# A change to a kernel

A Trainium2 kernel in raw Bass. Each change is traced through the code before it is run; then its result is given, and at the end why.

## The inputs

From the reference program:

~~~python
D_MODEL = 1024
BATCH = 1
SEQ = 1024
DEPTH = 1
DEC_BATCH = 8
DEC_SEQ = 8
PAST_LEN = 8192
PAGE_SIZE = 128
RET_HEADS = 4
RET_HD = 128
RET_W = RET_HEADS * RET_HD
RET_CHUNK = 128
RET_GN_EPS = 1e-5
ROPE_BASE = 10000.0
RWKV_HEADS = 8
RWKV_HD = 64
RWKV_W = RWKV_HEADS * RWKV_HD
DECAY_LORA = 64
AAA_LORA = 64
GATE_LORA = 128
RWKV_GN_EPS = 64e-5
RWKV_IN_W = 3 * RWKV_W + DECAY_LORA + AAA_LORA + GATE_LORA
O_GATE_A = 0
O_GATE_B = D_MODEL
O_RET = 2 * D_MODEL
O_RWKV = O_RET + 4 * RET_W
IN_W = O_RWKV + RWKV_IN_W
MEM_LEN = 256
X_HEADS = 4
X_HD = D_MODEL // X_HEADS
D_FF = 4 * D_MODEL
RMS_EPS = 1e-6
kernel_name = "retention_rwkv7_gated_hybrid_step"
_drawn_inputs = setup_inputs
def setup_inputs(seed: int = 0) -> dict:
    key = jax.random.key(seed)
    ks = iter(jax.random.split(key, 40))
    f32 = jnp.float32
    L = DEPTH
    def nrm(shape, scale):
        return jax.random.normal(next(ks), shape, f32) * scale
    def gain(shape):
        return 1.0 + nrm(shape, 0.01)
    d = {}
    d['x_prompt'] = nrm((BATCH, SEQ, D_MODEL), 1.0)
    d['x_sample'] = nrm((DEC_BATCH, DEC_SEQ, D_MODEL), 1.0)
    d['mem_prompt'] = nrm((BATCH, MEM_LEN, D_MODEL), 1.0)
    d['state_ret'] = nrm((L, DEC_BATCH, RET_HEADS, RET_HD, RET_HD), 0.1)
    d['state_wkv'] = nrm((L, DEC_BATCH, RWKV_HEADS, RWKV_HD, RWKV_HD), 0.1)
    d['state_shift'] = nrm((L, DEC_BATCH, RWKV_IN_W), 1.0)
    d['cache_mem_k'] = nrm((L, DEC_BATCH, MEM_LEN, X_HEADS, X_HD), 1.0)
    d['cache_mem_v'] = nrm((L, DEC_BATCH, MEM_LEN, X_HEADS, X_HD), 1.0)
    d['g_mix'] = gain((L, D_MODEL))
    d['w_in'] = nrm((L, D_MODEL, IN_W), D_MODEL ** -0.5)
    d['w_branch_a'] = nrm((L, RET_W, D_MODEL), RET_W ** -0.5)
    d['w_branch_b'] = nrm((L, RWKV_W, D_MODEL), RWKV_W ** -0.5)
    d['w_out'] = nrm((L, D_MODEL, D_MODEL), D_MODEL ** -0.5)
    d['mu_shift'] = jax.random.uniform(next(ks), (L, RWKV_IN_W), f32)
    d['w0'] = nrm((L, RWKV_W), 0.5) - 1.0
    d['w_decay_up'] = nrm((L, DECAY_LORA, RWKV_W), 0.1 * DECAY_LORA ** -0.5)
    d['a0'] = nrm((L, RWKV_W), 0.1)
    d['w_a_up'] = nrm((L, AAA_LORA, RWKV_W), 0.5 * AAA_LORA ** -0.5)
    d['w_g_up'] = nrm((L, GATE_LORA, RWKV_W), GATE_LORA ** -0.5)
    d['k_k'] = 0.85 + nrm((L, RWKV_W), 0.05)
    d['k_a'] = 1.0 + nrm((L, RWKV_W), 0.05)
    d['r_k'] = nrm((L, RWKV_HEADS, RWKV_HD), 0.1)
    d['lnx_g'] = gain((L, RWKV_W))
    d['lnx_b'] = nrm((L, RWKV_W), 0.01)
    d['g_cross'] = gain((L, D_MODEL))
    d['g_mem'] = gain((L, D_MODEL))
    d['w_cq'] = nrm((L, D_MODEL, D_MODEL), D_MODEL ** -0.5)
    d['w_ck'] = nrm((L, D_MODEL, D_MODEL), D_MODEL ** -0.5)
    d['w_cv'] = nrm((L, D_MODEL, D_MODEL), D_MODEL ** -0.5)
    d['w_co'] = nrm((L, D_MODEL, D_MODEL), D_MODEL ** -0.5)
    d['g_mlp'] = gain((L, D_MODEL))
    d['w_up'] = nrm((L, D_MODEL, D_FF), D_MODEL ** -0.5)
    d['w_down'] = nrm((L, D_FF, D_MODEL), D_FF ** -0.5)
    d['g_final'] = gain((D_MODEL,))
    return d
def setup_inputs(seed=0):
    import zlib
    import numpy as np
    out = dict(_drawn_inputs(seed))
    spreads = {}
    factors = {'g_mix': 3.957,
     'w_decay_up': 5.005,
     'k_k': 4.85,
     'lnx_g': 8.0,
     'lnx_b': 8.0,
     'g_cross': 8.0,
     'g_mem': 5.599,
     'g_mlp': 6.408,
     'g_final': 5.662}
    for name, (base, spread) in spreads.items():
        noise = np.random.default_rng([zlib.crc32(name.encode()), seed]).standard_normal(out[name].shape)
        drawn = base * np.exp(spread * noise) if base else spread * noise
        out[name] = jnp.asarray(drawn.astype(out[name].dtype))
    for name, factor in factors.items():
        out[name] = (out[name] * factor).astype(out[name].dtype)
    return out
~~~

## The kernel

This version passes the check below. Parts that the changes do not touch are left out, as marked.

~~~python
import math
from contextlib import ExitStack, contextmanager
import numpy as np
import concourse.bass as bass
from concourse import mybir
ALU = mybir.AluOpType
ACT = mybir.ActivationFunctionType
AX = mybir.AxisListType
F32 = mybir.dt.float32
F32R = mybir.dt.float32r
ds = bass.ds
P = 128
D = 1024
KT = D // P
SEQ = 1024
# ... lines 16 to 19 left out
CH = 364
TP = 3 * CH
RH, RHD = 4, 128
WH, WHD = 8, 64
PAIRS = WH // 2
XT = 14
LORA_T, GL_T = 12, 13
MEM = 256
XH = 4
C = 64
NB = 4
NBATCH = SEQ // (C * NB)
LEVELS = 6
SLEVELS = 3
RC = 128
DECAY_MAX = math.exp(-0.5)
RMS_EPS, RET_EPS, WKV_EPS = 1e-6, 1e-5, 64e-5
KK_SCALE = 2.0 ** 20
# ... lines 38 to 47 stand in the diff
SLOTS = S_MLP + 64
PAR = {}
# ... lines 50 to 58 left out
class Tally:
    def __init__(self, eng, sem, start=0):
        self.eng, self.sem, self.n, self.terms = eng, sem, start, []
# ... lines 62 to 66 left out
    def add(self, ins):
        ins.then_inc(self.sem, 1)
        self.n += 1
    def wait(self):
        self.eng.wait_ge(self.sem, self.value())
    @contextmanager
    def loop(self, i, trips, per):
        n0 = self.n
        self.terms.append((i, per))
        yield
        assert self.n - n0 == per, f"{self.sem}: {self.n - n0} a trip, not {per}"
        self.terms.pop()
        self.n = n0 + trips * per
def hybrid_step(nc, A):
    with ExitStack() as ctx:
        def sem(name):
            return ctx.enter_context(nc.semaphore(name))
        TB = TP * 4
        base = (nc.sbuf_base + 63) // 64 * 64
        END = nc.sbuf_usable_end
        oA = base
        oB = oA + 16 * TB
        oW = oB + 16 * TB
        oF = oW + 24576
        oE = oF + 8 * TB
        def at(name, shape, off, dt=F32):
            size = 4
            for s in shape[1:]:
                size *= s
            assert off + size <= END, (name, off, size, END)
            return nc.alloc_sbuf_tensor_at(name, shape, dt, offset=off)
        raw = at("w_raw", [P, 2, KT * P], oW)
        ws = at("w_split", [P, 2, 2, KT, P], oW + 8192, F32R)
        A_s = at("A_s", [P, KT, 2, TP], oA, F32R)
        B_s = at("B_s", [P, KT, 2, TP], oB, F32R)
        Af = at("Af", [P, KT, TP], oA)
        Bf = at("Bf", [P, KT, TP], oB)
        F = at("F", [P, KT, TP], oF)
        T0 = at("T0", [P, 4, TP], oE)
# ... lines 106 to 121 left out
        keep = at("keep", [P, TP], oB + XT * TB)
        oBt = (oB + 15 * TB + 31) // 32 * 32
# ... lines 124 to 134 left out
        ARR = at("ARR", [P, 2, NB, C], o2 + 10240)
# ... lines 136 to 138 left out
        QT = at("QT", [P, NB, C], o2 + 16384)
        ft = at("ft", [P, 4, NB, P], oE)
        WU = ft[:, 0:2, :, :].rearrange("p j c n -> p (j c) n").rearrange("p (c a) n -> p c a n", a=2)
        G0T = ft[:, 2, :, :]
        NTK = at("NTK", [P, 2, NB, P], oE + 8192)
        BKm = NTK
        Xbd = at("Xbd", [P, NB, P], oE + 12288)
# ... lines 146 to 154 stand in the diff
        Pm = at("Pm", [P, RH, RC], oE + 4096)
        qd = at("qd", [P, RH, RC], oE + 6144)
        ktok = at("ktok", [P, RH, RC], oE + 8192)
# ... lines 158 to 161 left out
        kdc = at("kdc", [P, 2, RH], oX + 4096)
# ... lines 163 to 168 stand in the diff
        qmk = at("qmk", [P, KT, NSEQ * 72], oA + 49152)
        kvc = at("kvc", [P, 2, 2, KT * MEM], oA)
# ... lines 171 to 178 left out
        ps = ctx.enter_context(nc.psum_tensor("ps", [P, 8, 512], F32))
        G = [ps[:, 3 * u:3 * u + 3, 0:CH] for u in range(2)]
        def tri(x):
            return x.rearrange("p (c n) -> p c n", c=3)
        def bank(b, *shape):
            n = int(np.prod(shape))
            v = ps[:, b, 0:n]
            if len(shape) == 2:
                v = v.rearrange("p (a n) -> p a n", a=shape[0])
            if len(shape) == 3:
                v = v.rearrange("p (a b n) -> p a b n", a=shape[0], b=shape[1])
            return v
# ... lines 191 to 193 left out
        d_w = [sem("d_w0"), sem("d_w1")]
        raw_free = sem("raw_free")
        w_taken = sem("w_taken")
        w_hi = sem("w_hi")
        w_ready = sem("w_ready")
        w_used = sem("w_used")
        g_done = sem("g_done")
        g_free = [sem("g_free0"), sem("g_free1")]
        o_dve, o_act = sem("o_dve"), sem("o_act")
        d_tab, d_mem, d_x, d_kvout = sem("d_tab"), sem("d_mem"), sem("d_x"), sem("d_kvout")
# ... lines 204 to 226 left out
            ("bm_ready", "gs_done", "gs_ready", "sn_done", "sn_ready", "so_done"))
# ... lines 228 to 234 stand in the diff
        rn_mean, rn_ctr, rn_sq, rn_var, rn_rs, rn_out = (sem(n) for n in
            ("rn_mean", "rn_ctr", "rn_sq", "rn_var", "rn_rs", "rn_out"))
# ... lines 237 to 259 stand in the diff
            pool.sem_inc(w_used, 1)
            with pool.Fori(0, SLOTS // 2) as i:
                for b in range(2):
                    pool.wait_ge(d_w[b], i * 16 + 16)
                    pool.wait_ge(w_used, i * 2 + (b + 1))
                    pool.sem_inc(w_taken, 1)
# ... lines 266 to 274 left out
        def _(pe):
            def mm(out, lhsT, rhs, start=True, stop=True, skip=False):
                return pe.matmul(out, lhsT, rhs, start=start, stop=stop, skip_group_check=skip)
            def open_slot(s):
                pe.wait_ge(w_ready, s + 1)
            def opened(mm0):
                mm0.then_inc(w_used, 1)
            def sets_empty(u):
                pe.wait_ge(g_free[0], u // 2 + 1)
                pe.wait_ge(g_free[1], u // 2 + 1)
            def unit(h, par, wpar, x, k0=0, kn=KT, xk=0, hold=None, first=True):
                pe.wait_ge(g_free[par], h + 1)
                for k in range(kn):
                    if hold is not None:
                        pe.wait_ge(hold[0], hold[1] + k + 1)
                    for n, (wp, xp) in enumerate(((0, 0), (0, 1), (1, 0))):
                        for c in range(3):
                            last = mm(G[par][:, c, :], ws[:, wpar, wp, k0 + k, :],
                                      x[:, xk + k, xp, c * CH:c * CH + CH],
                                      start=(k == 0 and n == 0), stop=(k == kn - 1 and n == 2))
                            if first and k == n == c == 0:
                                opened(last)
                last.then_inc(g_done, 1)
            def plain(s0, u0, n, x, hold=None):
                with pe.Fori(0, n // 2) as i:
                    for b in range(2):
                        open_slot(i * 2 + (s0 + b))
                        unit(i + u0 // 2, b, b, x, hold=hold)
# ... lines 303 to 323 left out
            with pe.Fori(0, 4) as i:
                for b in range(2):
# ... lines 326 to 334 left out
                    last.then_inc(g_done, 1)
# ... lines 336 to 338 left out
            wide_sum(u, 0, ones[:, :], T0[:, 1, :]).then_inc(ss_done, 1)
            hbase = 1
            plain(S_PW, u, XT, A_s, hold=(h_ready, hbase))
            u += XT
# ... lines 343 to 348 stand in the diff
                for c in range(nb):
                    mm(bank(0, 2, NB, C)[:, 0, c, :], ft[:, 1, c, :], Abuf[:, cols(c)])
# ... lines 351 to 355 left out
                for t in range(4):
# ... lines 357 to 362 stand in the diff
                    if lv > 1:
                        pe.wait_ge(lvl, lq + (lv - 1))
# ... lines 365 to 367 left out
                    if lv == 1:
# ... lines 369 to 374 stand in the diff
                            mm(bank(1, NB, C)[:, c, :], TTb[:, c, :], Xst[:, c, :])
                    pe.wait_ge(xbd_ready, lq + lv)
# ... lines 377 to 382 stand in the diff
                    last = mm(bank(4 + c // 2, 2, 2 * P)[:, c % 2, :], TTb[:, c, :],
# ... lines 384 to 386 left out
                pe.wait_ge(wu_act, q + 1)
# ... lines 388 to 394 stand in the diff
            with pe.Fori(0, PAIRS) as p:
# ... lines 396 to 406 left out
                with pe.Fori(0, NBATCH) as b:
                    pe.wait_ge(streams, p + 1)
                    q = p * 5 + b
                    lq = p * 22 + b * 5
# ... lines 411 to 428 left out
                lq = p * 22 + 20
# ... lines 430 to 451 left out
                pe.sem_inc(b_free, 1)
# ... lines 453 to 456 left out
                for c in range(3):
# ... lines 458 to 467 stand in the diff
                    last = mm(bank(0, RH, RC)[:, h, :], kst[:, h, :], F[:, h, ds(n * RC, RC)])
# ... lines 469 to 517 left out
            with pe.Fori(0, RH) as h:
                pe.wait_ge(rn_out, h + 1)
                for c in range(3):
                    last = mm(G[0][:, c, :], ones[:, :], F[:, ds(h, 1), c * CH:c * CH + CH].rearrange("p a n -> p (a n)"))
                last.then_inc(rn_mean, 1)
# ... lines 523 to 542 stand in the diff
                nonlocal u
                sets_empty(u)
                pe.wait_ge(ss_ready, n)
                wide_sum(u, 0, ones[:, :], T0[:, 1, :]).then_inc(ss_done, 1)
            rms_sum(3)
            plain(S_CQ, u, 8, B_s, hold=(h_ready, 9))
# ... lines 549 to 555 stand in the diff
                    for m in range(2):
# ... lines 557 to 619 left out
        def _(v):
            own = Tally(v, o_dve)
            def tt(out, a, b, op):
                return v.tensor_tensor(out, a, b, op)
            def tsc(out, a, s1, s2, op0, op1=None):
                return v.tensor_scalar(out, a, s1, s2, op0, op1) if op1 is not None else v.tensor_scalar(out, a, s1, None, op0)
            def stt(out, a, s, b, op0, op1):
                return v.scalar_tensor_tensor(out=out, in0=a, scalar=s, in1=b, op0=op0, op1=op1)
# ... lines 628 to 650 left out
            def rms_add(k, n0):
# ... lines 652 to 655 left out
                else:
                    v.wait_ge(sq_used, n1 + k)
                    ins = tt(T0[:, 1, :], T0[:, 1, :], T0[:, 2 + k % 2, :], ALU.add).then_inc(
# ... lines 659 to 698 left out
            def spread(dst, src, nb, cols):
                for h in range(2):
                    r = slice(64 * h, 64 * h + 64)
                    ins = v.tensor_copy(dst[r, 0:nb, 64 * h:64 * h + 64],
# ... lines 703 to 707 left out
            def dve_batch(p, b, q, lq, nb, levels, cols, strict, incl):
# ... lines 709 to 712 left out
                for k in range(2):
                    for h in range(2):
                        r = slice(64 * h, 64 * h + 64)
                        ins = tt(NTK[r, k, 0:nb, 64 * h:64 * h + 64], bank(0, 2, NB, C)[r, k, 0:nb, :],
# ... lines 717 to 730 left out
                for lv in range(1, levels):
                    v.wait_ge(x_done, lq + lv)
                    tt(Xst[:, 0:nb, :], bank(0, NB, C)[:, 0:nb, :], over(M_LV + lv, nb), ALU.mult).then_inc(xst_ready, 1)
                    v.wait_ge(y_done, lq + lv)
# ... lines 735 to 737 left out
                    v.wait_ge(lvl, lq + lv)
# ... lines 739 to 742 left out
                v.wait_ge(gq_done, q + 1)
# ... lines 744 to 750 stand in the diff
            per_pair = 14 + NBATCH * per_batch + per_sample + 3
            with v.Fori(0, PAIRS) as p, own.loop(p, PAIRS, per_pair):
# ... lines 753 to 800 left out
                for half in range(2):
                    if half:
                        v.wait_ge(sn_done, p * 2 + 1)
                    for k, src in ((0, Btok), (1, Ktok)):
                        ins = tt(BKm[:, k, :, :], src[:, 0:1, :].broadcast_to([P, NB, P]),
# ... lines 806 to 819 left out
                stt(tri(t1), G[0], -1.0 / WHD, tri(t1), ALU.mult, ALU.add).then_inc(ctr_ready, 1)
                v.wait_ge(vr_ready, p + 1)
                own.add(tt(t1, t1, t2, ALU.mult))
                own.wait()
                own.add(tsc(t1, t1, col("lg", p), col("lb", p), ALU.mult, ALU.add))
                own.wait()
                own.add(tt(t1, t1, t5, ALU.add))
# ... lines 827 to 850 stand in the diff
            v.sem_inc(r_s, 1)
# ... lines 852 to 854 left out
            with v.Fori(0, NR) as n, own.loop(n, NR, 3):
                v.wait_ge(r_oc, n + 1)
                tt(qd[:, :, :], F[:, 0:RH, ds(n * RC, RC)], qdc[:, :, :], ALU.mult).then_inc(r_qd, 1)
# ... lines 858 to 864 left out
                for h in range(RH):
                    ins = stt(Sr[:, h, :], Sr[:, h, :], cdec[h], bank(4, RH, RC)[:, h, :], ALU.mult, ALU.add)
# ... lines 867 to 879 left out
            for h in range(RH):
# ... lines 881 to 886 left out
                stt(S0r[:, h, :, :].rearrange("p s n -> p (s n)"), S0r[:, h, :, :].rearrange("p s n -> p (s n)"), sdec[h],
                    ps[:, 4:6, :].rearrange("p a n -> p (a n)"), ALU.mult, ALU.add).then_inc(rs_new, 1)
            v.wait_ge(r_oc, NR + 2)
            with v.Fori(0, RH) as h:
                Fh = F[:, ds(h, 1), :].rearrange("p a n -> p (a n)")
                v.wait_ge(rn_mean, h + 1)
                stt(tri(Fh), G[0], -1.0 / RHD, tri(Fh), ALU.mult, ALU.add).then_inc(rn_ctr, 1)
# ... lines 894 to 928 stand in the diff
            v.wait_ge(mg_s, KT)
            for k in range(KT):
                v.wait_ge(g_done, u + k + 1)
                v.wait_ge(d_xr[k % 2], 16 * (k // 2) + 16)
                tt(tri(F[:, k, :]), G[k % 2], tri(xr(k)), ALU.add).then_inc(g_free[k % 2], 1)
# ... lines 934 to 951 left out
            def att_copy(n, w, b0):
                v.wait_ge(at_tp, n + 1)
                for m in range(2):
                    ins = v.tensor_copy(attT[:, m, :, 0:w], bank(b0 + m, XH, P)[:, :, 0:w])
# ... lines 956 to 959 left out
            with v.Fori(0, NA) as n, own.loop(n, NA, 3):
# ... lines 961 to 963 left out
                for j in range(2):
                    ins = v.tensor_copy(oxf[:, 4 * j:4 * j + 4, :], bank(4 + j, 4, P))
# ... lines 966 to 1004 left out
        def _(a):
            own = Tally(a, o_act)
            def act(out, in_, f, **k):
                return a.activation(out, in_, f, **k)
            def load(out, src, s):
                a.dma_start(out, src).then_inc(s, 16)
# ... lines 1011 to 1030 left out
            def sets_read(u):
                a.wait_ge(g_free[0], u // 2 + 1)
                a.wait_ge(g_free[1], u // 2 + 1)
# ... lines 1034 to 1044 left out
            with a.Fori(0, 4) as i:
                for b in range(2):
                    a.wait_ge(g_done, i * 2 + (8 + b + 1))
                    act(Vm[:, :, ds(i * (2 * P) + b * P, P)], ps[:, 3 * b:3 * b + 2, 0:P], ACT.Copy).then_inc(g_free[b], 1)
# ... lines 1049 to 1055 left out
                    a.wait_ge(hf_ready, h0 + k + 1)
                    act(dst[:, k, 0, :], tmp[:, k, :], ACT.Copy).then_inc(hi_ready, 1)
# ... lines 1058 to 1064 stand in the diff
                for b in range(2):
                    a.wait_ge(g_done, i * 2 + (u + b + 1))
                    a.wait_ge(pw_mixed, i * 2 + (b + 1))
                    act(prw[:, b, 1:1 + TP].rearrange("p (c n) -> p c n", c=3), G[b], ACT.Copy).then_inc(g_free[b], 1)
                    own.add(act(psm[:, b:b + 1, :, 0], shst[:, ds(i * 2 + b, 1), :], ACT.Copy))
                    a.wait_ge(g_free[b], i + (u // 2 + 2))
                    own.add(act(psm[:, b, :, 1:1 + TS], prw[:, b, 1 + SEQ:1 + T].rearrange("p (s n) -> p s n", s=NSEQ), ACT.Copy))
                    own.add(act(nsh[:, ds(i * 2 + b, 1), 0:1], prw[:, b:b + 1, SEQ:SEQ + 1], ACT.Copy))
                    own.wait()
                    own.add(act(nsh[:, ds(i * 2 + b, 1), 1:9], psm[:, b:b + 1, :, TS], ACT.Copy))
                    own.wait()
                    a.sem_inc(pw_ready, 1)
            u += XT
            load(A["o_sh"], nsh[:, :, :], d_nsh)
            a.wait_ge(pw_mixed, XT + 2)
            own.add(act(xm[0:64, LORA_T, :], xm[0:64, LORA_T, :], ACT.Tanh))
            own.add(act(xm[:, GL_T, :], xm[:, GL_T, :], ACT.Tanh, scale=0.5))
# ... lines 1082 to 1088 stand in the diff
                a.wait_ge(b_free, q + 1)
                a.wait_ge(streams, p + 1)
                k_ = xm[:, ds(p + 4, 1), cols]
                for j, src in ((2, k_), (3, v_)):
                    for h in range(2):
                        r = slice(64 * h, 64 * h + 64)
                        ins = act(ft[r, j, 0:nb, 64 * h:64 * h + 64],
                                  src[r, :, :].rearrange("p a (c n) -> p (a c) n", c=nb), ACT.Copy)
                ins.then_inc(ft_act, 1)
                a.wait_ge(tk_done, q + 1)
                act(AV[:, 0:nb, 0, :], bank(3, NB, P)[:, 0:nb, :], ACT.Copy)
# ... lines 1100 to 1106 stand in the diff
                        r = slice(64 * h, 64 * h + 64)
                        ins = act(Xbd[r, 0:nb, 64 * h:64 * h + 64], Xst[r, 0:nb, :], ACT.Copy)
                    ins.then_inc(xbd_ready, 1)
# ... lines 1110 to 1120 stand in the diff
                    load(S0w[64 * h:64 * h + 64, :, 64 * h:64 * h + 64],
                         A["s0w"][ds(p * 2 + h, 1), :, :, :].rearrange("a k s n -> (a k) s n"), d_s0)
# ... lines 1123 to 1125 left out
                act(tri(t1), G[0], ACT.Tanh, scale=0.5, bias=col("hw0", p)).then_inc(tanh_done, 1)
                act(tri(t4), G[1], ACT.Tanh, scale=0.5, bias=col("ha0", p)).then_inc(tanh_done, 1)
# ... lines 1128 to 1134 left out
                act(PCs[:, 0:16], t2[:, 0:SEQ].rearrange("p (c n) -> p c n", n=C)[:, :, C - 1], ACT.Copy).then_inc(pc_ready, 1)
                act(PCs[:, 16:24], t2[:, SEQ:T].rearrange("p (c n) -> p c n", n=TS)[:, :, TS - 1], ACT.Copy).then_inc(pc_ready, 1)
                a.wait_ge(kk_cl, p + 1)
                own.add(act(t6, t6, ACT.Ln, scale=KK_SCALE))
                own.wait()
                act(t6, t6, ACT.Exp, scale=-0.5, bias=col("kkb")).then_inc(kk_rn, 1)
                with a.Fori(0, NBATCH) as b:
# ... lines 1142 to 1148 stand in the diff
                    act(Sst[:, 0, :], Sst[:, NB, :], ACT.Copy).then_inc(s_wrap, 1)
# ... lines 1150 to 1167 left out
                own.wait()
                act(t2, t2, ACT.Exp, scale=-0.5).then_inc(vr_ready, 1)
# ... lines 1170 to 1199 stand in the diff
                act(kst[:, :, :], F[:, 4:8, ds(n * RC, RC)], ACT.Copy).then_inc(r_stage, 1)
                act(vst[:, :, :], Vr[:, 0:4, ds(n * RC, RC)], ACT.Copy).then_inc(r_stage, 1)
# ... lines 1202 to 1204 left out
                act(F[:, 0:RH, ds(n * RC, RC)], bank(3, RH, RC), ACT.Copy).then_inc(r_oc, 1)
# ... lines 1206 to 1219 left out
            a.sem_inc(rn_out, 1)
            with a.Fori(0, RH) as h, own.loop(h, RH, 1):
                a.wait_ge(rn_ctr, h + 1)
                act(T0[:, 0:1, :], F[:, ds(h, 1), :], ACT.Square).then_inc(rn_sq, 1)
                a.wait_ge(rn_var, h + 1)
                a.wait_ge(rn_out, h + 1)
# ... lines 1226 to 1248 stand in the diff
            for k in range(KT):
                act(A_s[:, k, 0, :], F[:, k, :], ACT.Copy, scale=0.5).then_inc(mg_hi, 1)
# ... lines 1251 to 1254 left out
            for k in range(KT):
                a.wait_ge(g_free[k % 2], u // 2 + k // 2 + 2)
                residual_squares(k, 8)
# ... lines 1258 to 1265 stand in the diff
                Gk = ps[:, 3 * ((u + k) % 2):3 * ((u + k) % 2) + 3, :]
                own.add(act(qT[:, k, 0:2 * CH].rearrange("p (c n) -> p c n", c=2), Gk[:, 0:2, 0:CH], ACT.Copy))
                own.add(act(qT[:, k, 2 * CH:SEQ], Gk[:, 2, 0:SEQ - 2 * CH], ACT.Copy))
                act(qmk[:, k, :].rearrange("p (s n) -> p s n", n=72)[:, :, 0:TS],
                    Gk[:, 2, SEQ - 2 * CH:T - 2 * CH].rearrange("p (s n) -> p s n", s=NSEQ), ACT.Copy).then_inc(g_free[k % 2], 1)
            u += 8
            sets_read(u)
            a.sem_inc(q_ready, 8)
            NA = SEQ // P
            def soft(n, w, sc):
                a.wait_ge(at_mx, n + 1)
                for h in range(XH):
                    ins = act(pr[0:w, h, :], sc(h), ACT.Exp, scale=1.0 / 16.0, bias=sm[0:w, 4 + h:5 + h],
# ... lines 1279 to 1319 left out
            for k in range(KT):
                a.wait_ge(y_ready, k + 1)
                load(A["o_y"][:, k, :], F[:, k, :], d_y)
            a.wait_ge(d_y, 16 * KT)
# ... lines 1324 to 1330 stand in the diff
    inv = (1.0 / (np.float32(10000.0) ** (np.arange(half, dtype=np.float32) / half))).astype(np.float32)
    pos = np.concatenate([np.arange(SEQ), PAST + np.tile(np.arange(TS), NSEQ), np.zeros(TP - T)]).astype(np.float32)
    ang = (inv[:, None] * pos[None, :]).astype(np.float32).astype(f)
    t = {"cos": np.concatenate([np.cos(ang)] * 2), "sin": np.concatenate([-np.sin(ang), np.sin(ang)])}
    keep = np.ones(TP)
# ... lines 1336 to 1358 left out
def kernel(**inputs):
# ... lines 1360 to 1364 left out
    def slots(w):
        return w.reshape(w.shape[0] // P, P, w.shape[1] // P, P).transpose(2, 1, 0, 3)
    def feature(v):
        return v.T.reshape(-1, P, v.shape[0]).transpose(1, 0, 2)
# ... lines 1369 to 1384 stand in the diff
    par = np.concatenate([rows(x[n].reshape(-1)) for n in (
# ... lines 1386 to 1396 left out
    outs = {"o_y": (P, KT, TP), "o_mk": (P, KT, MEM), "o_mv": (P, 2, D), "o_sh": (P, XT, 9), "o_wp": (WH, 64, 64),
            "o_ws": (WH, 64, NSEQ, 64), "o_rp": (P, RH, RHD), "o_rs": (P, RH, NSEQ, RHD)}
# ... lines 1399 to 1404 stand in the diff
    sh = got["o_sh"].transpose(2, 1, 0).reshape(9, XT * P)
    return (y[None, :SEQ], y[SEQ:T].reshape(NSEQ, TS, D),
# ... lines 1407 to 1410 left out
~~~

## The check

Each version is built for the chip and then run in the instruction-level simulator with its race detector on. The run must end, and the outputs must be finite and agree with the reference within bounds. A version can fail by a data race, a semaphore race, a deadlock, NaN or inf, wrong values, a read of memory that it has not written, or a refusal by the build. The simulator fills memory that was never written with NaN and refuses most reads of bytes that still belong to an earlier tile.

## Change 1, to the kernel above

~~~diff
--- before.py
+++ after.py
@@ -38,10 +38,11 @@
 KK_MIN = 1e-24
 S_CK, S_CV = 0, 8
 S_PW = 16
-S_RET = S_PW + XT
-S_G = S_RET + 12
-S_MIX = S_G + 4
-S_OUT = S_MIX + 24
+S_SIDE = S_PW + XT
+SIDE = 32
+Z_Q, Z_V, Z_G, Z_GATE = 0, 8, 12, 16
+S_MIX = S_SIDE + SIDE
+S_OUT = S_MIX + 8
 S_CQ = S_OUT + 8
 S_CO = S_CQ + 8
 S_MLP = S_CO + 8
@@ -146,9 +147,9 @@
         PCs = at("PCs", [P, 24], oE + 14336)
         lw = at("lw", [P, P], oE + 14336 + 128)
         lgt = at("lgt", [P, P], oE + 14336 + 640)
-        assert 14336 + 1152 <= 4 * TB
+        assert 14336 + 1152 + 4 * CH <= 4 * TB
         Sst = at("Sst", [P, NB + 1, P], oBt)
-        assert oBt + 2560 <= oW
+        assert oBt + 2560 + 4 * CH <= oW
         S0w = at("S0w", [P, NSEQ, P], oX)
         kst = at("kst", [P, RH, RC], oE)
         vst = at("vst", [P, RH, RC], oE + 2048)
@@ -163,6 +164,9 @@
         vmk = at("vmk", [P, NSEQ, RHD], oB)
         Vr = Bf
         S0r = at("S0r", [P, RH, NSEQ, RHD], oB + 4 * TB)
+        zstg = [at("zstg0", [P, CH], oE + 14336 + 1152), at("zstg1", [P, CH], oBt + 2560)]
+        Zs = at("Zs", [P, 8, TP], oA + 8 * TB)
+        Z = at("Z", [P, 16, TP], oA)
         qT = at("qT", [P, KT, SEQ], oA)
         KTa = at("KTa", [P, KT, MEM], oA + 32768)
         Va = at("Va", [P, 2, D], oA + 40960)
@@ -228,7 +232,7 @@
         mn_done, ctr_ready, csq_ready, vr_done, vr_ready, gt_done, o_fin = (sem(n) for n in
             ("mn_done", "ctr_ready", "csq_ready", "vr_done", "vr_ready", "gt_done", "o_fin"))
         ohi, o_split = sem("ohi"), sem("o_split")
-        d_rope, sw_ready, ret_ready, d_rtab = sem("d_rope"), sem("sw_ready"), sem("ret_ready"), sem("d_rtab")
+        d_rope, ret_ready = sem("d_rope"), sem("ret_ready")
         r_stage, r_sc, r_tk, r_p, r_qd, r_kt, r_vt, r_o, r_ds, r_oc, r_s = (sem(n) for n in
             ("r_stage", "r_sc", "r_tk", "r_p", "r_qd", "r_kt", "r_vt", "r_o", "r_ds", "r_oc", "r_s"))
         d_s0r, d_rst, vm_ready, rs_done, rs_new = (sem(n) for n in ("d_s0r", "d_rst", "vm_ready", "rs_done", "rs_new"))
@@ -237,23 +241,62 @@
         rg_t, rg_hi, rg_f, rg_s = sem("rg_t"), sem("rg_hi"), sem("rg_f"), sem("rg_s")
         mg_f, mg_hi, mg_s, mg_fr = sem("mg_f"), sem("mg_hi"), sem("mg_s"), sem("mg_fr")
         d_xr, x1_ready = [sem("d_xr0"), sem("d_xr1")], sem("x1_ready")
-        q_ready, d_kva = sem("q_ready"), sem("d_kva")
+        q_ready = sem("q_ready")
         at_q, at_sc, at_mx, at_ex, at_nm, at_tp, at_tc, at_ox, at_of, at_hi, at_lo = (sem(n) for n in
             ("at_q", "at_sc", "at_mx", "at_ex", "at_nm", "at_tp", "at_tc", "at_ox", "at_of", "at_hi", "at_lo"))
         d_kc = [sem("d_kc0"), sem("d_kc1")]
         d_vc = [sem("d_vc0"), sem("d_vc1")]
         kc_used, vc_used = sem("kc_used"), sem("vc_used")
         up_f, up_hi, up_s = sem("up_f"), sem("up_hi"), sem("up_s")
-        d_rtab2, sw_free = sem("d_rtab2"), sem("sw_free")
+        d_rtab2 = sem("d_rtab2")
         y_ready, d_y = sem("y_ready"), sem("d_y")
+        side_done, side_free, side_out = sem("side_done"), sem("side_free"), sem("side_out")
+        d_side = [sem("d_side0"), sem("d_side1")]
+        d_q = [sem("d_q0"), sem("d_q1")]
+        d_vg, d_z = sem("d_vg"), sem("d_z")
         block = ctx.enter_context(nc.Block())
         @block.sync
         def _(sp):
-            with sp.Fori(0, SLOTS // 2) as i:
+            def load(out, src, s):
+                sp.dma_start(out, src).then_inc(s, 16)
+            def load_slot(i, b, s0):
+                sp.wait_ge(raw_free, i * 2 + (s0 + b + 1))
+                load(raw[:, b, :], A["w"][ds(i * 2 + (s0 + b), 1), :, :].rearrange("a p n -> p (a n)"), d_w[b])
+            for c in range(2):
+                sp.sem_inc(d_side[c], 16)
+            with sp.Fori(0, (S_SIDE + 2) // 2) as i:
                 for b in range(2):
-                    sp.wait_ge(raw_free, i * 2 + (b + 1))
-                    sp.dma_start(raw[:, b, :], A["w"][ds(i * 2 + b, 1), :, :].rearrange("a p n -> p (a n)")
-                                 ).then_inc(d_w[b], 16)
+                    load_slot(i, b, 0)
+            with sp.Fori(0, SIDE // 2) as i:
+                for b in range(2):
+                    load_slot(i, b, S_SIDE + 2)
+                    for c in range(3):
+                        sp.wait_ge(side_out, i * 6 + (3 * b + c + 1))
+                        sp.dma_start(A["z"][ds(i * 2 + b, 1), :, c * CH:c * CH + CH].rearrange("a p n -> p (a n)"),
+                                     zstg[(3 * b + c) % 2][:, :]).then_inc(d_side[(3 * b + c) % 2], 16)
+            for c in range(2):
+                sp.wait_ge(d_side[c], 24 * SIDE + 16)
+            sp.wait_ge(o_fin, PAIRS)
+            load(T0[:, 0, :], A["cos"], d_rope)
+            load(T0[:, 1, :], A["sin"], d_rope)
+            for t in range(8):
+                load(F[:, t, :], A["z"][Z_Q + t], d_q[t // 4])
+                load(Zs[0:64, t, :], A["z"][Z_Q + t, 64:128, :], d_q[t // 4])
+                load(Zs[64:128, t, :], A["z"][Z_Q + t, 0:64, :], d_q[t // 4])
+            sp.wait_ge(o_split, 4)
+            for t in range(4):
+                load(Vr[:, t, :], A["z"][Z_V + t], d_vg)
+            for t in range(8):
+                load(Z[:, t, :], A["z"][Z_GATE + t], d_z)
+            sp.wait_ge(ret_ready, 1)
+            for t in range(8, 16):
+                load(Z[:, t, :], A["z"][Z_GATE + t], d_z)
+            sp.wait_ge(r_stage, 2 * (SEQ // RC) + 2)
+            for t in range(4):
+                load(F[:, 4 + t, :], A["z"][Z_G + t], d_vg)
+            with sp.Fori(0, (SLOTS - S_MIX - 2) // 2) as i:
+                for b in range(2):
+                    load_slot(i, b, S_MIX + 2)
         @block.gpsimd
         def _(pool):
             pool.sem_inc(raw_free, 2)
@@ -343,6 +386,20 @@
             sets_empty(u)
             pe.wait_ge(lora_act, 2)
             pe.sem_inc(b_free, 1)
+            def side(p, b, h):
+                w, c, half = h // 6, h % 6 // 2, h % 2
+                if half == 0:
+                    if c == 0:
+                        pe.wait_ge(w_ready, p * 8 + b * 2 + (S_SIDE + w + 1))
+                    pe.wait_ge(side_free, p * 24 + b * 6 + (h // 2 + 1))
+                for k in range(4 * half, 4 * half + 4):
+                    for n, (wp, xp) in enumerate(((0, 0), (0, 1), (1, 0))):
+                        last = mm(ps[:, 7, 0:CH], ws[:, w, wp, k, :], A_s[:, k, xp, c * CH:c * CH + CH],
+                                  start=(k == n == 0), stop=(k == 7 and n == 2))
+                        if c == k == n == 0:
+                            opened(last)
+                if half:
+                    last.then_inc(side_done, 1)
             def pe_batch(p, b, q, lq, nb, levels, cols):
                 pe.wait_ge(ft_dve, q + 1)
                 pe.wait_ge(ft_act, q + 1)
@@ -357,6 +414,9 @@
                     for c in range(nb):
                         last = pe.transpose(bank(3 + t, NB, P)[:, c, :], ft[:, t, c, :], ident[:, :])
                 last.then_inc(tk_done, 1)
+                if nb == NB:
+                    side(p, b, 0)
+                    side(p, b, 1)
                 pe.wait_ge(inv_ready, q + 1)
                 pe.wait_ge(tk_ready, q + 1)
                 for lv in range(1, levels):
@@ -369,6 +429,8 @@
                         for c in range(nb):
                             last = mm(bank(3, NB, P)[:, c, :], NTK[:, 1, c, :], Vtok[:, c, :])
                         last.then_inc(av_done, 1)
+                    if nb == NB:
+                        side(p, b, 2 * lv)
                     if lv < levels - 1:
                         pe.wait_ge(xst_ready, lq + lv)
                         for c in range(nb):
@@ -377,6 +439,8 @@
                     for c in range(nb):
                         last = mm(bank(2, NB, P)[:, c, :], Xbd[:, c, :], TTb[:, c, :])
                     last.then_inc(y_done, 1)
+                    if nb == NB:
+                        side(p, b, 2 * lv + 1)
                 pe.wait_ge(lvl, lq + levels - 1)
                 pe.wait_ge(av_ready, q + 1)
                 for c in range(nb):
@@ -388,7 +452,7 @@
                 for c in range(nb):
                     if nb == NB:
                         mm(bank(6, NB, P)[:, c, :], WU[:, c, 0, :], Btok[:, c, :])
-                    last = mm(bank(7, NB, C)[:, c, :], WU[:, c, 0, :], ARR[:, 0, c, :])
+                    last = mm(bank(0, NB, C)[:, c, :], WU[:, c, 0, :], ARR[:, 0, c, :])
                 last.then_inc(gq_done, 1)
             def xm_r(p, cols):
                 return xm[:, ds(p, 1), cols].rearrange("p a n -> p (a n)")
@@ -458,10 +522,7 @@
                     last = mm(G[0][:, c, :], lgt[:, :], xm[:, GL_T, c * CH:c * CH + CH])
                 last.then_inc(gt_done, 1)
                 pe.wait_ge(o_fin, p + 1)
-            plain(S_RET, u, 12, A_s)
-            u += 12
-            sets_empty(u)
-            pe.wait_ge(ret_ready, 12)
+            pe.wait_ge(ret_ready, 1)
             with pe.Fori(0, SEQ // RC) as n:
                 pe.wait_ge(r_stage, n * 2 + 2)
                 for h in range(RH):
@@ -523,20 +584,13 @@
                 pe.wait_ge(rn_sq, h + 1)
                 wide_sum(0, 1, ones[:, :], T0[:, 0, :]).then_inc(rn_var, 1)
             pe.wait_ge(rn_out, RH + 1)
-            plain(S_G, u, 4, A_s)
-            u += 4
-            pe.wait_ge(o_split, 4)
-            pe.wait_ge(rg_s, 4)
+            pe.wait_ge(rg_s, 5)
             with pe.Fori(0, 4) as i:
-                for j in range(4):
-                    open_slot(i * 6 + (S_MIX + j))
-                    unit(i * 4 + (u + j) // 2, j % 2, j % 2, A_s)
                 for j in range(2):
-                    open_slot(i * 6 + (S_MIX + 4 + j))
+                    open_slot(i * 2 + (S_MIX + j))
                     for m in range(2):
-                        un = u + 4 + 2 * j + m
-                        unit(i * 4 + un // 2, m, j % 2, B_s, k0=4 * m, kn=4, xk=4 * j, first=(m == 0))
-            u += 32
+                        unit(i * 2 + (u // 2 + j), m, j, B_s, k0=4 * m, kn=4, xk=4 * j, first=(m == 0))
+            u += 16
             plain(S_OUT, u, 8, A_s, hold=(mg_s, 0))
             u += 8
             def rms_sum(n):
@@ -549,7 +603,7 @@
             u += 8
             sets_empty(u)
             pe.wait_ge(q_ready, 8)
-            pe.wait_ge(d_kva, 32)
+            pe.wait_ge(d_kvout, 64)
             def values(n, w, mem_v):
                 for t in range(KT):
                     h = t // 2
@@ -744,7 +798,7 @@
                 if nb == NB:
                     own.add(tt(G0T[:, :, :], bank(6, NB, P), ident[:, :].rearrange("p (a n) -> p a n", a=1).broadcast_to([P, NB, P]),
                                ALU.add))
-                tt(QT[:, 0:nb, :], bank(7, NB, C)[:, 0:nb, :],
+                tt(QT[:, 0:nb, :], bank(0, NB, C)[:, 0:nb, :],
                    xm[:, ds(p, 1), cols].rearrange("p a (c n) -> p (a c) n", c=nb), ALU.add).then_inc(gq_ready, 1)
             per_batch = 10 + (LEVELS - 2) + 1
             per_sample = 10 + (SLEVELS - 2) + 2
@@ -827,24 +881,23 @@
                 own.wait()
                 v.wait_ge(gt_done, p + 1)
                 tt(tri(r_), tri(t1), G[0], ALU.mult).then_inc(o_fin, 1)
+            for c in range(2):
+                v.wait_ge(d_side[c], 24 * SIDE + 16)
             for k in range(4):
                 v.wait_ge(ohi, k + 1)
                 tt(B_s[:, 4 + k, 1, :], xm[:, k, :], B_s[:, 4 + k, 0, :].bitcast(F32), ALU.subtract).then_inc(o_split, 1)
             v.wait_ge(o_split, 4)
             v.wait_ge(d_rope, 32)
-            v.sem_inc(sw_free, 2)
-            with v.Fori(0, 4) as i, own.loop(i, 4, 2):
-                for b in range(2):
-                    t = i * 2 + b
-                    v.wait_ge(sw_ready, i * 2 + (b + 1))
-                    own.add(tt(tri(T0[:, 2 + b, :]), tri(T0[:, 2 + b, :]), tri(T0[:, 1, :]), ALU.mult))
-                    tt(F[:, ds(t, 1), :].rearrange("p a (c n) -> p (a c) n", c=3), G[b], tri(T0[:, 0, :]), ALU.mult
-                       ).then_inc(g_free[b], 1)
-                    own.wait()
-                    v.wait_ge(g_free[b], i + (S_RET // 2 + 2))
-                    tt(F[:, ds(t, 1), :], F[:, ds(t, 1), :], T0[:, 2 + b:3 + b, :], ALU.add).then_inc(sw_free, 1)
-            v.wait_ge(sw_free, 10)
-            v.sem_inc(ret_ready, 8)
+            for t in range(8):
+                v.wait_ge(d_q[t // 4], 4 * 48)
+                own.add(tt(Zs[:, t, :], Zs[:, t, :], T0[:, 1, :], ALU.mult))
+                own.add(tt(F[:, t, :], F[:, t, :], T0[:, 0, :], ALU.mult))
+                own.wait()
+                ins = tt(F[:, t, :], F[:, t, :], Zs[:, t, :], ALU.add)
+                if t < 7:
+                    own.add(ins)
+            ins.then_inc(ret_ready, 1)
+            v.wait_ge(ret_ready, 1)
             v.wait_ge(d_rtab2, 48)
             own.add(v.memset(Sr[:, :, :], 0.0))
             own.wait()
@@ -894,35 +947,34 @@
                 v.wait_ge(rn_rs, h + 1)
                 tt(Fh, Fh, T0[:, 1, :], ALU.mult).then_inc(rn_out, 1)
             v.wait_ge(rn_out, RH + 1)
-            GF = S_G
-            with v.Fori(0, 2) as i, own.loop(i, 2, 2):
+            with v.Fori(0, 2) as i, own.loop(i, 2, 4):
                 for b in range(2):
                     t = i * 2 + b
                     v.wait_ge(rg_t, i * 2 + (b + 1))
-                    stt(tri(T0[:, b, :]), tri(T0[:, b, :]), 1.0, G[b], ALU.add, ALU.mult).then_inc(g_free[b], 1)
-                    v.wait_ge(g_free[b], i + (GF // 2 + 2))
-                    tt(T0[:, 2 + b:3 + b, :], T0[:, b:b + 1, :], F[:, ds(t, 1), :], ALU.mult).then_inc(rg_f, 1)
+                    own.add(stt(T0[:, 2 + b:3 + b, :], T0[:, 2 + b:3 + b, :], 1.0, F[:, ds(t + 4, 1), :], ALU.add, ALU.mult))
+                    own.wait()
+                    tt(T0[:, 2 + b:3 + b, :], T0[:, 2 + b:3 + b, :], F[:, ds(t, 1), :], ALU.mult).then_inc(rg_f, 1)
                     v.wait_ge(rg_f, i * 2 + (b + 1))
                     v.wait_ge(rg_hi, i * 2 + (b + 1))
                     own.add(stt(B_s[:, ds(t, 1), 1, :], T0[:, 2 + b:3 + b, :], 0.5, B_s[:, ds(t, 1), 0, :].bitcast(F32),
                                 ALU.mult, ALU.subtract))
-            own.wait()
-            v.sem_inc(rg_s, 4)
-            u = S_MIX
-            v.sem_inc(mg_f, 2)
+                    own.wait()
+                    v.sem_inc(rg_s, 1)
+            u = S_SIDE
             with v.Fori(0, 4) as i:
+                v.wait_ge(rg_t, i * 4 + 8)
                 for m in range(2):
-                    for b in range(2):
-                        v.wait_ge(g_free[b], i * 4 + (u // 2 + 3))
-                    v.wait_ge(g_done, i * 8 + (u + 4 + m + 1))
-                    stt(tri(T0[:, 2 * m, :]), tri(T0[:, 2 * m, :]), 1.0, G[m], ALU.add, ALU.mult).then_inc(g_free[m], 1)
+                    za = Z[:, ds(i * 4 + 2 * m, 1), :].rearrange("p a (c n) -> p (a c) n", c=3)
+                    v.wait_ge(g_done, i * 4 + (u + m + 1))
+                    stt(za, za, 1.0, G[m], ALU.add, ALU.mult).then_inc(g_free[m], 1)
                 for m in range(2):
-                    v.wait_ge(g_done, i * 8 + (u + 6 + m + 1))
-                    stt(tri(T0[:, 2 * m + 1, :]), tri(T0[:, 2 * m + 1, :]), 1.0, G[m], ALU.add, ALU.mult).then_inc(g_free[m], 1)
-                    v.wait_ge(g_free[m], i * 4 + (u // 2 + 5))
-                    tt(F[:, ds(i * 2 + m, 1), :], T0[:, 2 * m:2 * m + 1, :], T0[:, 2 * m + 1:2 * m + 2, :], ALU.add
+                    zb = Z[:, ds(i * 4 + (2 * m + 1), 1), :].rearrange("p a (c n) -> p (a c) n", c=3)
+                    v.wait_ge(g_done, i * 4 + (u + 2 + m + 1))
+                    stt(zb, zb, 1.0, G[m], ALU.add, ALU.mult).then_inc(g_free[m], 1)
+                    v.wait_ge(g_free[m], i * 2 + (u // 2 + 3))
+                    tt(F[:, ds(i * 2 + m, 1), :], Z[:, ds(i * 4 + 2 * m, 1), :], Z[:, ds(i * 4 + (2 * m + 1), 1), :], ALU.add
                        ).then_inc(mg_f, 1)
-            u += 32
+            u += 16
             for k in range(KT):
                 v.wait_ge(mg_hi, k + 1)
                 stt(A_s[:, k, 1, :], F[:, k, :], 0.5, A_s[:, k, 0, :].bitcast(F32), ALU.mult, ALU.subtract).then_inc(mg_s, 1)
@@ -1058,7 +1110,7 @@
             rms_hi(2, 1, F, A_s)
             a.wait_ge(d_kvout, 32)
             a.sem_inc(kv_ready, 2)
-            load(keep[:, :], A["keep"], d_rtab)
+            load(keep[:, :], A["keep"], d_x)
             a.wait_ge(pw_pad, 1)
             u = 16
             with a.Fori(0, XT // 2) as i, own.loop(i, XT // 2, 8):
@@ -1082,7 +1134,7 @@
             own.wait()
             a.sem_inc(lora_act, 1)
             a.wait_ge(d_nsh, 16)
-            a.wait_ge(d_rtab, 16)
+            a.wait_ge(d_x, 16 * KT + 16)
             a.sem_inc(nsh_ready, 1)
             a.wait_ge(s_zero, 1)
             def act_batch(p, b, q, nb, cols, v_):
@@ -1100,7 +1152,15 @@
                 act(Btok[:, 0:nb, :], bank(4, NB, P)[:, 0:nb, :], ACT.Copy)
                 act(Ktok[:, 0:nb, :], bank(5, NB, P)[:, 0:nb, :], ACT.Copy)
                 act(Vtok[:, 0:nb, :], bank(6, NB, P)[:, 0:nb, :], ACT.Copy).then_inc(tk_ready, 1)
-            def act_levels(q, lq, nb, levels):
+            def side_read(p, b, g):
+                a.wait_ge(side_done, p * 24 + b * 6 + (g + 1))
+                a.wait_ge(d_side[g % 2], p * 192 + b * 48 + (16 * (g // 2) + 16))
+                act(zstg[g % 2][:, :], ps[:, 7, 0:CH], ACT.Copy).then_inc(side_out, 1)
+                a.wait_ge(side_out, p * 24 + b * 6 + (g + 1))
+                a.sem_inc(side_free, 1)
+            def act_levels(q, lq, nb, levels, p=None, b=None):
+                if nb == NB:
+                    side_read(p, b, 0)
                 for lv in range(1, levels):
                     a.wait_ge(xst_ready, lq + lv)
                     for h in range(2):
@@ -1110,11 +1170,14 @@
                     if lv == 1:
                         a.wait_ge(av_done, q + 1)
                         act(AV[:, 0:nb, 1, :], bank(3, NB, P)[:, 0:nb, :], ACT.Copy).then_inc(av_ready, 1)
+                    if nb == NB:
+                        side_read(p, b, lv)
                 a.wait_ge(wu_done, q + 1)
                 if nb > 2:
                     act(WU[:, 2:4, :, :].rearrange("p c a n -> p c (a n)"), bank(5, 2, 2 * P), ACT.Copy).then_inc(wu_act, 1)
                 else:
                     a.sem_inc(wu_act, 1)
+            a.sem_inc(side_free, 1)
             with a.Fori(0, PAIRS) as p, own.loop(p, PAIRS, 2):
                 a.wait_ge(s_zero, p + 1)
                 for h in range(2):
@@ -1142,7 +1205,7 @@
                     q = p * 5 + b
                     cols = ds(b * (NB * C), NB * C)
                     act_batch(p, b, q, NB, cols, xm[:, ds(p + 8, 1), cols])
-                    act_levels(q, p * 22 + b * 5, NB, LEVELS)
+                    act_levels(q, p * 22 + b * 5, NB, LEVELS, p, b)
                     a.wait_ge(oc_done, q + 1)
                     act(t1[:, cols].rearrange("p (c n) -> p c n", c=NB), bank(2, NB, C), ACT.Copy).then_inc(oc_ready, 1)
                     a.wait_ge(s_ready, p * 16 + b * 4 + 4)
@@ -1170,30 +1233,18 @@
                 a.wait_ge(d_wst, p * 64 + 64)
                 a.wait_ge(o_fin, p + 1)
                 a.sem_inc(s_zero, 1)
+            for c in range(2):
+                a.wait_ge(d_side[c], 24 * SIDE + 16)
             for k in range(4):
                 act(B_s[:, 4 + k, 0, :], xm[:, k, :], ACT.Copy).then_inc(ohi, 1)
             a.wait_ge(o_split, 4)
-            load(T0[:, 0, :], A["cos"], d_rope)
-            load(T0[:, 1, :], A["sin"], d_rope)
             load(S0r[:, :, :, :], A["s0r"], d_s0r)
             a.wait_ge(o_fin, PAIRS)
             load(dmk[:, :, :], A["dmk"], d_rtab2)
             load(qdc[:, :, :], A["qdc"], d_rtab2)
             load(kdc[:, :, :], A["kdc"], d_rtab2)
-            with a.Fori(0, 4) as i:
-                for b in range(2):
-                    a.wait_ge(g_done, i * 2 + (u + b + 1))
-                    a.wait_ge(sw_free, i * 2 + (b + 1))
-                    act(tri(T0[0:64, 2 + b, :]), G[b][64:128], ACT.Copy)
-                    act(tri(T0[64:128, 2 + b, :]), G[b][0:64], ACT.Copy).then_inc(sw_ready, 1)
-            with a.Fori(0, 2) as i:
-                for b in range(2):
-                    a.wait_ge(g_done, i * 2 + (u + 8 + b + 1))
-                    act(Vr[:, ds(i * 2 + b, 1), :].rearrange("p a (c n) -> p (a c) n", c=3), G[b], ACT.Copy).then_inc(g_free[b], 1)
-            u += 12
-            sets_read(u)
-            a.sem_inc(ret_ready, 4)
-            a.wait_ge(ret_ready, 12)
+            a.wait_ge(d_vg, 64)
+            a.wait_ge(ret_ready, 1)
             a.sem_inc(r_oc, 1)
             NR = SEQ // RC
             with a.Fori(0, NR) as n:
@@ -1226,23 +1277,19 @@
                 own.add(act(tri(T0[:, 1, :]), G[1], ACT.Ln, scale=1.0 / RHD, bias=col("rete")))
                 own.wait()
                 act(T0[:, 1, :], T0[:, 1, :], ACT.Exp, scale=-0.5).then_inc(rn_rs, 1)
-            a.wait_ge(rn_out, RH + 1)
+            a.wait_ge(d_vg, 128)
+            a.sem_inc(rg_s, 1)
             with a.Fori(0, 2) as i:
                 for b in range(2):
-                    a.wait_ge(g_done, i * 2 + (u + b + 1))
-                    act(tri(T0[:, b, :]), G[b], ACT.Tanh, scale=0.5).then_inc(rg_t, 1)
+                    a.wait_ge(rg_s, i * 2 + (b + 1))
+                    act(T0[:, 2 + b:3 + b, :], F[:, ds(i * 2 + (4 + b), 1), :], ACT.Tanh, scale=0.5).then_inc(rg_t, 1)
                     a.wait_ge(rg_f, i * 2 + (b + 1))
                     act(B_s[:, ds(i * 2 + b, 1), 0, :], T0[:, 2 + b:3 + b, :], ACT.Copy, scale=0.5).then_inc(rg_hi, 1)
-            u += 4
-            a.wait_ge(rg_s, 4)
-            with a.Fori(0, 4) as i:
-                for j in range(4):
-                    a.wait_ge(g_done, i * 8 + (u + j + 1))
-                    if j == 0:
-                        a.wait_ge(mg_f, i * 2 + 2)
-                    act(tri(T0[:, j, :]), G[j % 2], ACT.Tanh, scale=0.5).then_inc(g_free[j % 2], 1)
-            u += 32
-            a.wait_ge(mg_f, 10)
+            a.wait_ge(d_z, 16 * 16)
+            with a.Fori(0, 8) as i:
+                act(Z[:, ds(i * 2, 2), :], Z[:, ds(i * 2, 2), :], ACT.Tanh, scale=0.5).then_inc(rg_t, 2)
+            u += 16
+            a.wait_ge(mg_f, 8)
             a.wait_ge(g_done, u)
             load(T0[:, 0, :], A["x"][:, 0, :], d_xr[0])
             load(xr2[:, :], A["x"][:, 1, :], d_xr[1])
@@ -1258,8 +1305,8 @@
             u += 8
             rms_hi(3, 9, Af, B_s)
             a.wait_ge(h_ready, 17)
-            load(KTa[:, :, :], A["o_mk"], d_kva)
-            load(Va[:, :, :], A["o_mv"], d_kva)
+            load(KTa[:, :, :], A["o_mk"], d_kvout)
+            load(Va[:, :, :], A["o_mv"], d_kvout)
             a.wait_ge(mg_fr, 1)
             for k in range(KT):
                 a.wait_ge(g_done, u + k + 1)
@@ -1324,7 +1371,7 @@
             a.wait_ge(d_nsh, 16)
             a.wait_ge(d_wst, 64 * PAIRS)
             a.wait_ge(d_rst, 32)
-            a.wait_ge(d_kvout, 32)
+            a.wait_ge(d_kvout, 64)
 def _tables():
     f = np.float64
     half = RHD // 2
@@ -1369,16 +1416,16 @@
     w_in = slots(x["w_in"][0])
     o_ret, o_pw = 2 * D // P, (2 * D + 4 * RH * RHD) // P
     ba, bb = slots(x["w_branch_a"][0]), slots(x["w_branch_b"][0])
+    gates = w_in[:o_ret].reshape(2, KT, P, KT, P).swapaxes(0, 1).reshape(2 * KT, P, KT, P)
     mix = []
     for i in range(4):
-        mix += [w_in[2 * i:2 * i + 1], w_in[8 + 2 * i:9 + 2 * i], w_in[2 * i + 1:2 * i + 2], w_in[9 + 2 * i:10 + 2 * i]]
         mix += [np.concatenate([b[2 * i], b[2 * i + 1]], 1)[None] for b in (ba, bb)]
     up = slots(x["w_up"][0])
     down = x["w_down"][0]
     mlp = []
     for g in range(4):
         mlp += [up[8 * g:8 * g + 8], slots(down[D * g:D * g + D])]
-    w = np.concatenate([slots(x["w_ck"][0]), slots(x["w_cv"][0]), w_in[o_pw:], w_in[o_ret:o_pw], *mix,
+    w = np.concatenate([slots(x["w_ck"][0]), slots(x["w_cv"][0]), w_in[o_pw:], w_in[o_ret:o_pw], gates, *mix,
                         slots(x["w_out"][0]), slots(x["w_cq"][0]), slots(x["w_co"][0]), *mlp])
     assert w.shape[0] == SLOTS
     tok = np.concatenate([x["x_prompt"][0], x["x_sample"].reshape(NS, D), np.zeros((TP - T, D), np.float32)])
@@ -1399,6 +1446,7 @@
     nc = _bacc.Bacc("TRN2", target_bir_lowering=False, num_devices=1, dynamic_dma_scratch_size=2048)
     A = {k: nc.dram_tensor(k, v.shape, F32, kind="ExternalInput").ap() for k, v in arrays.items()}
     A.update({k: nc.dram_tensor(k, v, F32, kind="ExternalOutput").ap() for k, v in outs.items()})
+    A["z"] = nc.dram_tensor("z", (SIDE, P, TP), F32, kind="Internal").ap()
     hybrid_step(nc, A)
     got = _run(nc, [arrays], core_ids=[0]).results[0]
     y = got["o_y"].transpose(2, 1, 0).reshape(TP, D)
~~~

### Trace

1. Hunks in order.
 - Constants: S_SIDE=30, SIDE=32, S_MIX=62, S_OUT=70.
 - Buffers: `zstg` in oE and oBt; `Zs` and `Z` over oA.
 - Semaphores: side_*, d_side, d_q, d_vg, d_z added; sw_*, d_rtab, d_kva dropped.
 - sync: three weight loops, spills to DRAM `z`, reloads.
 - PE: `side` in bank 7; the QT product moves to bank 0; S_RET, S_G and gate units go; mix shrinks to 16 units.
 - DVE: rope from F/Zs; new rg and mix loops.
 - ACT: `side_read`, keep on d_x, gate tanh in Z, KTa/Va on d_kvout.
 - Host: gate order, DRAM `z`.

2. Weight slots. S_CQ=78, S_CO=86, S_MLP=94, SLOTS=158. The sync loops load 0..31, 32..63, then (158-64)/2=47 pairs, 64..157. Every slot is loaded once and parity holds, since 30, 62 and 70 are even. Host order is 16 ck/cv, 14 pw, 16 q/k/v/g, 16 gates, 8 mix, which matches Z_Q=0, Z_V=8, Z_G=12, Z_GATE=16. `swapaxes(0, 1)` gives a0,b0,a1,b1, so tiles 4i+2m and 4i+2m+1 are branches a and b of output tile 2i+m, as DVE reads them.

3. Does the sync queue block its own producer? In spill trip j it loads slot 32+j and then waits for the three `side_out` of slot 30+j. Slot 31+j, which PE wants next, was loaded in trip j-1. Raw space for 32+j needs slot 30+j split, which pool does after slot 29+j is opened. That is already past, so no cycle arises.

4. `side` trips. h=0,1 come after the transposes, and lv=1..5 gives h=2..11. So w=0,1, c=0..2 and two halves: two slots per batch, 16 batches, 32 slots. `opened` fires only at c=k=n=0, once per slot. The last h=11 is w=1, c=2, half 1, k=7, n=2, which stops and increments side_done. The two halves accumulate in bank 7 while other starts fall in other banks; a start clears only its own 2 KiB bank, as the Trainium skill's PSUM page states.

5. Handshake. side_free starts at 1. Group (p,b,g) needs p*24+b*6+g+1, and ACT adds one after each read completes (`a.wait_ge(side_out, ...)`). ACT waits d_side at 16+16*(previous uses of that stage): first 16, group 2 of batch 0 32, next batch 64. The last target is 3*192+3*48+48=768, and the final total is 784=24*32+16. The next DMA on a stage is issued only after ACT's write, which waited for the preceding DMA. Thus one transfer per semaphore is in flight and no partial counts mix. The seed of 16 comes from sync before its DMAs. The DMA page's table asks that a semaphore be 0 at first DMA use; here it is 16. The waits count that 16 consistently, but whether a tool objects is not shown.

6. Could PE and ACT lock? PE finishes h=0,1 before waiting for tk_ready; ACT posts tk_ready, then reads group 0. At level lv ACT posts xbd_ready (and av_ready at lv 1) before `side_read(lv)`, while PE's second half follows y. Dependences only run forward. The sample batch takes the small-nb branch (nb ≤ 2 by the `else` form), so it skips sides.

7. Bank 0 for QT. Its former contents are x products; DVE consumes level 5 before the lvl that PE awaits with `lq + levels - 1`. DVE reads QT before gq_ready. The PE lines following gq_done are left out, but QT itself feeds the output product. Bank 7: ACT's read of group 5 precedes wu_act, which PE awaits, so a later bank 7 use in the batch would also be ordered behind that read.

8. Stage bytes. zstg0 is at oE+15488..16944, below 4*4368=17472 and after lgt, which ends at 15488. zstg1 starts 2560 past oBt, ending 4016 plus at most 31 of rounding, below 4368. B_s tile 7 later covers zstg1; both ACT and DVE now wait d_side 784 before writing B_s. T0 loads follow the same wait.

9. Reloads. sync waits both d_side at 784 before reading `z`, so the DRAM writes have landed and PE has finished with A_s. F and T0 are written after o_fin=4, behind the last pair's chain. Each d_q gets 4*3*16=192. Zs takes the upper half of oA, Z 0..7 the lower half; Z 8..15 waits ret_ready. Vr waits o_split=4, after xm 0..3 is read. The two d_vg rounds cannot mix, since ACT waits 64 before r_stage can reach 18. Left-out sample lines decide whether K in F is still read after r_stage 18; PE's main loop uses the `kst` copy.

10. Rope. The two multiplies are followed by own.wait, then the add. Is ret_ready at t=7 enough for earlier Zs reads? Those are covered by preceding own.waits. PE now waits only ret_ready; it gets V through r_stage, which ACT issues after d_vg 64. The lost sets_empty is covered by the one before the pairs, as no unit runs between.

11. rg loop. rg_s is 1 from ACT, then one per tile. ACT's tile t waits t+1, so T0[2+b] is free; PE waits 5. DVE's own adds are two per tile, four per trip. Dropping ACT's rn_out wait exposes T0[1], but ACT now writes T0[2] and T0[3].

12. Mix counts. PE u=30: the first unit has h=15 and needs g_free 16, equal to 1+15. Per trip four units; DVE awaits g_done 31,32,33,34, and g_free 18 before adding, covering both za and zb. Last trip: 46 and 24. rg_t target i*4+8 equals 4 from rg plus 4(i+1) gate tiles. `then_inc(rg_t, 2)` is unusual on an engine instruction: the Bass notes speak of compute increments of 1 as a "can", and sequencers already add 8. No printed line shows a refusal.

13. After mix, ACT overwrites Z through A_s only at mg_f=8 and g_done=46, when all Z reads are done. Later u is 46 on all three engines.

14. Merged semaphores. keep is issued after rms_hi has consumed x, making d_x 144 if x came in eight loads (lines left out). d_kvout had reached 32 before the new loads, so 64 requires both; the final wait agrees.

15. Weighing. No certain fault appears. The riskiest access is the Zs/Z overlay of A_s, closed by sync's d_side 784 waits and `ret_ready`. Residual doubt lies in the increment of 2, the seeded DMA semaphore and left-out buffer placements. The forecast is a pass.

Verdict before the run: it passes the check (chance of passing: 77 in 100).

### Result

The version passed the check.

## Why change 1 passed

A near version failed with a data race:

~~~text
RaceCondition: Single-core race (core 0)
WRITE(B_s_52) without proper synchronization with prior op READ(zstg1_107) that updates d_side1 to 784, but this WRITE only waited on d_side1 >= 768. The prior op is SDMA packets on HWDGE queue of SP (qSPDynamicHW) engines 0,1,2,3,4,5,6,7,8,9,10,11,12,13,14,15 (#159 on engine 0).
Prior Instruction I-227 :  SP DMACopy out=[dt.float32@z_set:R[SP_tmp_225][[1092, 128], [1, 364]], R64[SP_bcreg1_lo:SP_bcreg1_hi]] in=[dt.float32@zstg1_107_set:[[364, 128], [1, 364]], R64[SP_bcreg1_lo:SP_bcreg1_hi]] queue=qSPDynamicHW mode=Copy oob_is_err=True cce_op=AluOpType.bypass single_packet=False ant_dge_precooked=True  update:S[d_side1]+=16
[cut]
~~~

From that version to this one:

~~~diff
--- before.py
+++ after.py
@@ -882,4 +882,6 @@
                 v.wait_ge(gt_done, p + 1)
                 tt(tri(r_), tri(t1), G[0], ALU.mult).then_inc(o_fin, 1)
+            for c in range(2):
+                v.wait_ge(d_side[c], 24 * SIDE + 16)
             for k in range(4):
                 v.wait_ge(ohi, k + 1)
@@ -1232,4 +1234,6 @@
                 a.wait_ge(o_fin, p + 1)
                 a.sem_inc(s_zero, 1)
+            for c in range(2):
+                a.wait_ge(d_side[c], 24 * SIDE + 16)
             for k in range(4):
                 act(B_s[:, 4 + k, 0, :], xm[:, k, :], ACT.Copy).then_inc(ohi, 1)
~~~

`zstg1` starts at `oBt + 2560` and is 1456 bytes long. `oBt` is `oB + 15 * TB` rounded up, so it lies in the low plane of `B_s` tile 7. DVE writes that plane at k=3 through `B_s[:, 4 + k, 1, :]`.

The last spill reads `zstg1` by DMA. Each stage makes 48 transfers, so `d_side[1]` ends at 16 + 48*16 = 784. The last `side_read` (p=3, b=3, g=5) waits 576+144+48 = 768, which covers 47 of them. sync's own 784 wait reaches DVE only through `d_rope`, after the split.

The near version lacks both added waits. Its message names a `B_s` write that "only waited on d_side1 >= 768" against the `zstg1` read that makes 784. The cut text does not name the writer; DVE's k=3 subtract is likely, since ACT's high planes miss `zstg1`. Here `v.wait_ge(d_side[c], 24 * SIDE + 16)` orders it directly, and ACT's wait does so through `ohi`. Whether one alone suffices was not run.

The rule comes from the message and the skill's DMA page: a wait that stops short of a DMA's full completion increment does not by itself show that the DMA is finished with its bytes.

The trace in hindsight. Step 8 decided it: it places `zstg1` under `B_s` tile 7 and closes that with the 784 waits on ACT and DVE. Step 5 supplies the counts. Step 15 instead ranked the Zs/Z overlay as riskiest; the near run points to step 8's place. 

Steps 3, 6, 7, 9 and 14 lean partly on left-out lines: the pool's split, the sample batch, the lines after `gq_done`, the later use of K in F and the eight x loads.

The pass settles, for the checker, step 5's seeded semaphore and step 12's `then_inc(rg_t, 2)`. It settles neither for the chip: the Trainium skill's overview says compute semaphores increment by 1, and its DMA page wants a DMA semaphore at 0 at first use.

To carry over. When a staging buffer for outgoing DMAs overlays a later tile, check that the engine overwriting it is ordered behind the last transfer's full count, not just the count the stage's refill waited for.
